# A change to a kernel

A Trainium2 kernel in raw Bass. Each change is traced through the code before it is run; then its result is given, and at the end why.

## The inputs

From the reference program:

~~~python
D_MODEL = 1024
BATCH = 1
SEQ = 512
DEPTH = 2
DEC_BATCH = 8
DEC_SEQ = 16
PAST_LEN = 512
CHUNK = 64
N_EVEN = (DEPTH + 1) // 2
N_ODD = DEPTH // 2
HEAD_DIM = 64
MIX_WIDTH = D_MODEL
FOX_WIDTH = MIX_WIDTH // 2
FOX_HEADS = FOX_WIDTH // HEAD_DIM
RW_WIDTH = MIX_WIDTH - FOX_WIDTH
RW_HEADS = RW_WIDTH // HEAD_DIM
W_LORA = 64
A_LORA = 64
G_LORA = 128
FOX_COLS = 3 * FOX_WIDTH + FOX_HEADS
RW_OFF_W = 3 * RW_WIDTH
RW_OFF_A = RW_OFF_W + W_LORA
RW_OFF_G = RW_OFF_A + A_LORA
RW_COLS = RW_OFF_G + G_LORA
EVEN_IN = FOX_COLS + RW_COLS
Q_BLOCK = 128
GM_CHUNK = 128
GM_GROUPS = 8
GM_WIDTH = D_MODEL
GM_GDIM = GM_WIDTH // GM_GROUPS
D_FF = 2816
FFN_RES_SCALE = 0.5
RMS_EPS = 1e-6
LN_EPS = 1e-5
GN_EPS = 64e-5
kernel_name = 'fox_rwkv7_gmlp_streaming_step'
~~~

The reference program's inputs, by name, type and shape:

~~~text
x_prompt: float32 [1, 512, 1024]
x_sample: float32 [8, 16, 1024]
cache_fox_k: float32 [1, 8, 512, 8, 64]
cache_fox_v: float32 [1, 8, 512, 8, 64]
cache_fox_logf: float32 [1, 8, 512, 8]
state_rwkv: float32 [1, 8, 8, 64, 64]
state_rwkv_shift: float32 [1, 8, 1, 1792]
norm_g: float32 [2, 6, 1024]
ffn_w_in: float32 [2, 2, 1024, 5632]
ffn_w_out: float32 [2, 2, 2816, 1024]
even_w_in: float32 [1, 1024, 3336]
fox_bf: float32 [1, 8]
rw_mu: float32 [1, 1792]
rw_w0: float32 [1, 512]
rw_w2: float32 [1, 64, 512]
rw_a0: float32 [1, 512]
rw_a2: float32 [1, 64, 512]
rw_g2: float32 [1, 128, 512]
rw_kk: float32 [1, 512]
rw_ka: float32 [1, 512]
rw_rk: float32 [1, 8, 64]
rw_ln_g: float32 [1, 512]
rw_ln_b: float32 [1, 512]
even_w_out: float32 [1, 1024, 1024]
gm_w_in: float32 [1, 1024, 2048]
gm_ln_g: float32 [1, 1024]
gm_ln_b: float32 [1, 1024]
gm_w_s: float32 [1, 8, 128, 128]
gm_b_s: float32 [1, 8, 128]
gm_w_out: float32 [1, 1024, 1024]
~~~

## The kernel

This version passes the check below. Parts that the changes do not touch are left out, as marked.

~~~python
import math
from contextlib import ExitStack
import concourse.bass as bass
from concourse import mybir
F32 = mybir.dt.float32
F32R = mybir.dt.float32r
ALU = mybir.AluOpType
ACT = mybir.ActivationFunctionType
AX = mybir.AxisListType.X
P = 128
D = 1024
KD = D // P
SEQ = 512
NSEQ, NEW = 8, 16
TT = SEQ // P + NSEQ * NEW // P
TOK = TT * P
# ... lines 17 to 20 left out
OUT_N = D // 512
FOXH, HEAD = 8, 64
# ... lines 23 to 27 left out
EVEN_BANKS = (4, 5, 6, 7, 0)
ODD_BANKS = (1, 2, 3, 4, 5)
# ... lines 30 to 37 left out
    at, out = 0, {}
# ... lines 39 to 43 left out
RW_DVE = {
    "first": """
        thrk pad kkr+ sig_g+ e+ scan+ ka+ kmod+ floor+ rbar+ khat+ p_end+ kk+ abar+ kka+ bhat+ bonus+ gb0+ gb1+ q_first+ q_unit+
    """.split(),
    "prompt": """
        gk0 gk1 lo-- kkr+ sig_g+ tn2 qn2 e+ scan+ yc- tn3 qn3 ka+ kmod+ tn4 qn4 rbar+ khat+ floor+
        tn5 qn5 p_end+ qn6 yn- kk+ abar+ kka+ bhat+ u0 bonus+ gb0+ sadd0 s0 gb1+ u1 q_first+ q_unit+
# ... lines 51 to 58 stand in the diff
    "first": """
        tanh_w+ tanh_g+ kk_sq+ sig_w+ sig_a+ ts0 ts1 p+ p_inv+ gate+ ts2 ts3 log+ inverse+
    """.split(),
    "prompt": """
        tanh_w+ tanh_g+ t_first hi-- b_tok k_tok v_tok a_tok y1a2 y1b2 sig_w+ G y1a3 y1b3 sig_a+
        kk_sq+ gate+ y1a4 y1b4 y_sq- p+ p_inv+ y1a5 y1b5 log+ y_log- y1a6 y1b6 y_inverse- inverse+ W
        u0 y_affine- u1 yt0 yt1
# ... lines 66 to 72 stand in the diff
    "first": """
        lora_wa+ lora_g+ ts0 ts1 norm+ ts2 ts3 bonus+ gram_b+
    """.split(),
    "prompt": """
        q_turn gram_k turn_b turn_k turn_v turn_a y1a2 y1b2 lora_wa+ tn2 qn2 G lora_g+ y1a3 y1b3
        mean- tn3 qn3 y1a4 y1b4 tn4 qn4 y1a5 y1b5 norm+ var- tn5 qn5 y1a6 y1b6 KV0 KV1 qn6 U W bonus+
        WS0 YB0 gram_b+ BU0 YA0 WS1 YB1 BU1 YA1
# ... lines 80 to 86 stand in the diff
    "first": """
        rk+ lt2+
    """.split(),
# ... lines 90 to 97 left out
    at, n = {}, 0
# ... lines 99 to 107 left out
def before(stage, what):
    total = 0
    for name, counts in STAGES.items():
        if name == stage:
            return total
        total += counts[what]
    raise KeyError(stage)
def build(nc, io):
    ctx = ExitStack()
    with ctx:
        def sb(name, shape, dt=F32):
            return ctx.enter_context(nc.sbuf_tensor(name, shape, dt))
        def sem(name):
            return ctx.enter_context(nc.semaphore(name))
        x = sb("x", [P, TT, D])
        y = sb("y", [P, TT, D])
        act_hi = sb("act_hi", [P, KD, TOK], F32R)
        act_lo = sb("act_lo", [P, KD, TOK], F32R)
# ... lines 126 to 128 left out
        with ExitStack() as states:
            state_raw, streams_state = (states.enter_context(nc.sbuf_tensor(n, [P, 4, NSEQ, HEAD], F32))
# ... lines 131 to 157 left out
        with ExitStack() as even:
            def eb(name, shape, dt=F32):
                return even.enter_context(nc.sbuf_tensor(name, shape, dt))
# ... lines 161 to 164 left out
            with ExitStack() as fox:
                def fb(name, shape, dt=F32):
                    return fox.enter_context(nc.sbuf_tensor(name, shape, dt))
# ... lines 168 to 184 left out
            with ExitStack() as wkv:
                def wb(name, shape, dt=F32):
                    return wkv.enter_context(nc.sbuf_tensor(name, shape, dt))
                rw_const = wb("rw_const", [P, RWC_N - 2 * 512])
                lora_wa, lora_g = wb("lora_wa", [P, 512]), wb("lora_g", [P, 512])
                tanh_w, sig_g = wb("tanh_w", [P, P]), wb("sig_g", [P, P])
# ... lines 191 to 200 stand in the diff
                return odd.enter_context(nc.sbuf_tensor(name, shape, F32))
            u_cols = ob("u_cols", [P, KD, TOK])
            ws, ws_t = ob("ws", [P, KD, P]), ob("ws_t", [P, KD, P])
            ws_new, ws_new_t = ob("ws_new", [P, KD, P]), ob("ws_new_t", [P, KD, P])
# ... lines 205 to 228 left out
        two_heads, eye, stream_rows = (rwc[n] for n in ("two_heads", "eye", "stream_rows"))
# ... lines 230 to 242 left out
        b_tok, k_tok, v_tok, a_tok = (xn_buf[:, 512 * i:512 * i + 512] for i in range(4))
        raw0, raw1 = (pair_raw[i][:, :, :].rearrange("p k c -> p (k c)") for i in range(2))
        G, u_tok, bT, kT = raw0[:, 0:512], raw0[:, 512:1024], raw1[:, 0:512], raw1[:, 512:1024]
        u_state, y_state = t0, t1
        rwflat = rw[:, :, :].rearrange("p i c -> p (i c)")
        state_out = rwflat[:, 0:2048].rearrange("p (j s k) -> p j s k", j=4, s=NSEQ)
        spread_u, spread_v = (rwflat[:, 4096 + 2048 * i:6144 + 2048 * i].rearrange("p (h s v) -> p h s v", h=8, s=4)
                              for i in range(2))
        ps = ctx.enter_context(nc.psum_tensor("ps", [P, 8, 512], F32))
# ... lines 252 to 260 left out
        s_row_raw = [sem("row_raw0"), sem("row_raw1")]
        s_row_hi = sem("row_hi_written")
        s_row_lo = sem("row_lo_written")
        s_row_mm = sem("row_products")
        s_out = sem("outputs_summed")
        s_evict = sem("outputs_read")
# ... lines 267 to 278 left out
        s_store, s_rsp = sem("y_stored"), sem("prompt_state_stored")
# ... lines 280 to 289 left out
        s_rwd, s_rwa, s_rwe, s_rwp = (sem(f"rw_{n}_steps") for n in ("dve", "act", "pe", "pool"))
# ... lines 291 to 295 left out
        s_early, s_ub, s_ug, s_gu = (sem(n) for n in ("early_rows_loaded", "u_times_bias", "u_times_gain", "gain_part"))
# ... lines 297 to 314 left out
        def sp_pair(sp, n, src_of):
            for c in range(2):
                sp.wait_ge(s_pair_lo[c], n + 1)
                sp.dma_start(pair_raw[c][:, :, :], src_of(c)).then_inc(s_pair_raw[c], 16)
# ... lines 319 to 328 stand in the diff
            act.activation(pair_hi[c][:, :, :], pair_raw[c][:, :, :], ACT.Copy).then_inc(s_pair_hi[c], 1)
        def dve_split_pair(dve, c, n):
# ... lines 331 to 333 left out
        def ring(base):
            return 2 if base == before("even_in", 1) else RING
        def act_split_row(act, i, base, half_base):
            n = ring(base)
            raw = early(i, base)
# ... lines 339 to 348 stand in the diff
        def dve_split_row(dve, i, base):
            n = ring(base)
            dve.wait_ge(s_row_hi, base + i + 1)
            raw = early(i, base)
            if raw is None:
                raw = row_raw[i % 2][:, :]
            dve.tensor_tensor(row_lo[i % n][:, :], raw, row_hi[i % n][:, :].bitcast(F32),
                              ALU.subtract).then_inc(s_row_lo, 1)
# ... lines 357 to 386 left out
        def split_ahead(eng, split, n):
            for c in range(2):
                split(eng, c, n)
        def row_products(pe, kt, base, left_hi, left_lo, g, k, t):
            i, bank = g * kt + k, (ODD_BANKS if g % 2 else EVEN_BANKS)[t]
            n = ring(base)
            for w, a in ((row_hi, left_hi), (row_hi, left_lo), (row_lo, left_hi)):
                mm = pe.matmul(ps[:, bank, :], a[:, k, t * P:(t + 1) * P], w[i % n][:, :],
                               start=(k == 0 and w is row_hi and a is left_hi),
                               stop=(k == kt - 1 and w is row_lo))
            if t == TT - 1:
                mm.then_inc(s_row_mm, 1)
            elif k == kt - 1:
                mm.then_inc(s_out, 1)
# ... lines 401 to 409 stand in the diff
                    for t in range(TT):
                        if k == 0 and g % 2 == 0 and t == 0:
                            pe.wait_ge(s_evict, (group_base + g) * TT + 1)
                        if k == 0 and g == 0 and t == TT - 1 and pairs_read is not None:
                            for h in range(2):
                                pe.wait_ge(s_pair_read[h], pairs_read)
                        if k == 0 and g % 2 == 1 and t == 3:
                            pe.wait_ge(s_evict, (group_base + g - 1) * TT + 3)
                        products(g, k, t)
                if by_row < kt:
                    for t in range(TT):
                        for k in range(by_row, kt):
                            if t == 0:
                                pe.wait_ge(s_row_lo, base + g * kt + k + 3)
                            if t >= 2 and k == by_row + 4 and m < NORMS:
                                if t == 2:
                                    pe.wait_ge(s_evict, (group_base + g) * TT + 1)
                                pe_turn(pe, m, t - 2)
                            products(g, k, t)
        def wait_output(eng, g, t, kt, base, group_base):
            if t < TT - 1:
                eng.wait_ge(s_out, (group_base + g) * (TT - 1) + t + 1)
            else:
                eng.wait_ge(s_row_mm, base + (g + 1) * kt)
        def splits_and_outputs(kt, groups, split, evict, last=True, first=0):
# ... lines 435 to 445 left out
        LOAD_AHEAD, SPLIT_AHEAD = 8, 4
        def first_pair_of(stage, c=0):
            n = before(stage, 0) + c * FF_K
            if stage == "even_in":
                src = lambda half: ew_in[:, :, half * P:(half + 1) * P]
            elif stage == "gm_in":
                src = lambda half: gm_in.rearrange("(k p) n -> p k n", p=P)[:, :, half * P:(half + 1) * P]
            else:
                f = int(stage[-1])
                w_in = io["ffn_w_in"][f // 2, f % 2].rearrange("(k p) n -> p k n", p=P)
                src = lambda half: w_in[:, :, c * FF_K * P + half * D_FF:c * FF_K * P + half * D_FF + P]
            return lambda sp: sp_pair(sp, n, src)
# ... lines 458 to 469 left out
        def pe_ffn(pe, f, m, m_next):
            for c in range(FF_CHUNKS):
                n0, r0, _, g0 = ffn_counts(f"ffn{f}", c)
# ... lines 473 to 483 left out
        def act_ffn(act, f, m):
            for c in range(FF_CHUNKS):
                n0, r0, h0, g0 = ffn_counts(f"ffn{f}", c)
# ... lines 487 to 508 left out
        def dve_ffn(dve, f):
            for c in range(FF_CHUNKS):
                n0, r0, h0, g0 = ffn_counts(f"ffn{f}", c)
# ... lines 512 to 534 left out
                def evict(g, t):
                    wait_output(dve, g, t, FF_K, r0, g0)
                    bank = (ODD_BANKS if g % 2 else EVEN_BANKS)[t]
                    dst = y[:, t, g * 512:(g + 1) * 512]
                    if c == 0:
                        dve.tensor_copy(dst, ps[:, bank, :]).then_inc(s_evict, 1)
                    else:
                        dve.wait_ge(s_evict, g0 * TT + 1)
                        dve.tensor_tensor(dst, dst, ps[:, bank, :], ALU.add).then_inc(s_evict, 1)
# ... lines 544 to 546 left out
        def act_norm_halves(act, m, groups):
            act.activation(warm[:, :], eps[:, 0:1], ACT.Sqrt)
            first = 10 * (m - 1)
            for t in range(TT):
                act.wait_ge(s_evict, (groups - 2) * TT + t + 2)
                if first + t:
                    act.wait_ge(s_sq[0], first + t)
                act.activation(squares[0][:, 0:512], y[:, t, 0:512], ACT.Square,
                               accum_out=stat[:, 0, t:t + 1]).then_inc(s_sq[0], 1)
# ... lines 556 to 583 left out
        def act_norm(act, m, scale, groups):
            first = 10 * (m - 1)
# ... lines 586 to 672 left out
        def sp_norm_gains(sp, m):
            layer, i = divmod(m, 3)
            if m:
                pl, pi = divmod(m - 1, 3)
                if m > 1:
                    sp.wait_ge(s_yg[0], 5 * (m - 1))
                    sp.wait_ge(s_yg[1], 5 * (m - 1))
                sp.dma_start(g_post[:, :], io["norm_g"][pl, 2 * pi + 1:2 * pi + 2, :].broadcast_to([P, D]))\
                  .then_inc(s_gpost, 16)
            if m < NORMS:
                if m:
                    sp.wait_ge(s_xn, 5 * m)
                sp.dma_start(g_pre[:, :], io["norm_g"][layer, 2 * i:2 * i + 1, :].broadcast_to([P, D]))\
                  .then_inc(s_gpre, 16)
# ... lines 687 to 1061 left out
        def pe_streams(pe):
# ... lines 1063 to 1087 left out
            def scores(b):
# ... lines 1089 to 1097 left out
                pe.matmul(ps[:, 5, 0:P], sel_all[:, b, :], c_all[:, SEQ:TOK], start=False, stop=False,
                          skip_group_check=True)
                pe.matmul(ps[:, 5, 0:P], ident[:, :], new_mask[:, b, :], start=False, stop=True,
                          skip_group_check=True).then_inc(s_sc2, 1)
# ... lines 1102 to 1226 left out
        def pool_streams(pool):
# ... lines 1228 to 1231 left out
            for h in range(2):
                rows = slice(64 * h, 64 * h + 64)
# ... lines 1234 to 1247 left out
        def head(j, h):
            return slice(P * j + HEAD * h, P * j + HEAD * h + HEAD)
        def part(n):
            return slice(HEAD * n, HEAD * n + HEAD)
# ... lines 1252 to 1257 left out
        def centred(X):
            return (t6, t7) if X == LAST else (yc, ysq)
# ... lines 1260 to 1263 left out
        V, A, E, L = (step_counts(steps) for steps in (RW_DVE, RW_ACT, RW_PE, RW_POOL))
# ... lines 1265 to 1267 left out
            def step(ins, name):
                assert next(names) == name, name
                ins.then_inc(signal, 1)
            return step
        DECAY = 0.5 * math.exp(-0.5)
        LAST = TT - 1
        def sp_rwkv_loads(sp):
# ... lines 1275 to 1280 left out
            sp.dma_start(lora_g[:, :], io["rw_g2"][0]).then_inc(s_rwc, 16)
            for j in range(4):
                for h in range(2):
# ... lines 1284 to 1293 stand in the diff
                else:
# ... lines 1295 to 1300 stand in the diff
            step(act.activation(sig_g[:, :], mixed(X, 13, 14)[:, 0, :], ACT.Tanh, scale=0.5), "tanh_g+")
        def act_kk_square(act, X, step):
            act.wait_ge(s_rwd, V["kkr", X])
            step(act.activation(t7, t6, ACT.Square), "kk_sq+")
        def act_sigmoid(act, X, step, i):
            act.wait_ge(s_rwe, E["lora_wa", X])
# ... lines 1307 to 1316 left out
        def act_gate(act, X, step):
            act.wait_ge(s_rwe, E["lora_g", X])
# ... lines 1319 to 1557 left out
        def pe_var(pe, X, step, bank):
            pe.wait_ge(s_rwa, A["y_sq", X])
            step(pe.matmul(ps[:, bank, :], two_heads, centred(X)[1], start=True, stop=True), "var-")
# ... lines 1561 to 1574 left out
        def pe_chunk(pe, X, step, c):
            g = 2 * X + c
            S = state[g % 2]
# ... lines 1578 to 1604 left out
            for src, keys in ((v_tok, gK), (u_tok, gB[X % 2])):
                for j, h, hh in each_head():
                    mm = pe.matmul(ps[part(h), 6 + c, part(j)],
                                   src[part(c), head(j, h)] if src is v_tok else src[part(c), part(hh)],
                                   keys[part(c), hh, 64:128], start=False, stop=(j == 3 and src is u_tok),
                                   skip_group_check=True)
# ... lines 1611 to 1617 left out
        def pe_rwkv_tile(pe, X):
# ... lines 1619 to 1636 left out
            if X:
                pe.wait_ge(s_rwa, A["gate", X + 1])
# ... lines 1639 to 1649 left out
        def pe_rwkv_streams(pe):
# ... lines 1651 to 1653 left out
            pe.wait_ge(s_rwd, V["s1", X - 1])
            pe.wait_ge(s_rwa, A["k_tok", X])
# ... lines 1656 to 1670 left out
            pe.wait_ge(s_rwa, A["ts3", -1])
            pe.wait_ge(s_rwa, A["prompt_state", X])
            pe.wait_ge(s_rwa, A["W", X])
            for q in range(NSEQ):
                for j, h, hh in each_head():
                    at = 4 * 512 + 256 * j + 2 * NEW * q
# ... lines 1677 to 1683 stand in the diff
                for c in range(2):
                    mm = pe.matmul(ps[part(c), h, part(j)], F4(u_state)[part(h), j, part(c)], ident[part(h), part(h)],
                                   start=False, stop=(j == 3), skip_group_check=True)
# ... lines 1687 to 1693 stand in the diff
                        mm = pe.matmul(ps[part(h), 6 + c, part(j)],
                                       src[part(c), head(j, h)] if src is v_tok else src[part(c), part(hh)],
# ... lines 1696 to 1733 stand in the diff
            if X > 1:
                act_y_hi(act, X - 2, step, "hi--")
            for bank, name, dst in ((4, "b", b_tok), (5, "k", k_tok), (6, "v", v_tok), (7, "a", a_tok)):
                act.wait_ge(s_rwe, E[f"turn_{name}", X])
                step(act.activation(dst, ps[:, bank, :], ACT.Copy), f"{name}_tok")
        def act_y1(act, X, step, lv):
            for i, name in enumerate("ab"):
                act.wait_ge(s_rwe, E[f"y1{name}{lv}", X])
                step(act.activation(y1[:, 256 * i:256 * i + 256], ps[:, i, 0:256], ACT.Copy), f"y1{name}{lv}")
        def act_G(act, X, step):
            act.wait_ge(s_rwe, E["G", X])
            step(act.activation(G, ps[:, 7, :], ACT.Copy), "G")
        def act_W(act, X, step):
            act.wait_ge(s_rwe, E["W", X])
            step(act.activation(ar[X % 2][:, :, 0, :].rearrange("p j (c t) -> p c j t", c=2),
                                ps[:, 2:4, 0:256].rearrange("p c (j t) -> p c j t", j=4), ACT.Copy), "W")
        def act_u(act, X, step, c):
            act.wait_ge(s_rwe, E[f"WS{c}", X])
            step(act.activation(u_tok[part(c), 0:256], ps[part(c), 0, 0:256], ACT.Copy), f"u{c}")
        def act_yt(act, X, step, c):
            act.wait_ge(s_rwe, E[f"YA{c}", X])
            if X:
                act.wait_ge(s_rwd, V["yc", X - 1])
            step(act.activation(F4(y_t)[:, :, part(c)], ps[:, 6 + c, 0:256].rearrange("p (j t) -> p j t", j=4), ACT.Copy),
                 f"yt{c}")
        def act_y_square(act, X, step, name):
            act.wait_ge(s_rwd, V["yc", X])
            step(act.activation(centred(X)[1], centred(X)[0], ACT.Square), name)
        def act_y_log(act, X, step, bank, tail):
            act.wait_ge(s_rwe, E["var", X])
            step(act.activation(centred(X)[1], ps[:, bank, :], ACT.Ln, bias=eps[:, 2:3], scale=1 / HEAD), "y_log" + tail)
        def act_y_root(act, X, step, tail):
            act.wait_ge(s_rwa, A["y_log", X])
            step(act.activation(centred(X)[1], centred(X)[1], ACT.Exp, scale=-0.5), "y_inverse" + tail)
        def act_y_affine(act, X, step, name):
            act.wait_ge(s_rwd, V["yn", X])
# ... lines 1770 to 1773 left out
        def act_y_hi(act, X, step, name):
            act.wait_ge(s_rwd, V["y_gate", X])
# ... lines 1776 to 1806 left out
        def act_rwkv_streams(act):
# ... lines 1808 to 1810 left out
            act.wait_ge(s_rwe, E["prompt_state", X])
            step(act.activation(prompt_state[:, :], ps[:, 5, 0:256], ACT.Copy), "prompt_state")
            act_y1(act, X, step, 2)
            act_y1(act, X, step, 3)
# ... lines 1815 to 1838 stand in the diff
            dve.wait_ge(s_rwe, E["gram_b", X])
            step(dve.tensor_tensor(gB[X % 2][:, 4 * h:4 * h + 4, :], F4(ps[:, 2 + h, :]),
                                   same(rwc["tril_s" if X == LAST else "tril_p"], 4), ALU.mult), f"gb{h}+")
# ... lines 1842 to 1846 left out
        def dve_gram_k(dve, X, step):
            dve.wait_ge(s_rwe, E["gram_k", X])
# ... lines 1849 to 1851 left out
        def dve_tn(dve, X, step, lv):
            dve.wait_ge(s_rwe, E[f"tn{lv}", X])
# ... lines 1854 to 1858 left out
        def dve_qn(dve, X, step, lv):
            dve.wait_ge(s_rwe, E[f"qn{lv}", X])
            dve.wait_ge(s_rwd, V["q_unit" if lv == 2 else f"qn{lv - 1}", X])
            step(dve.tensor_tensor(q_inv, q_inv, ps[:, 3, :], ALU.add), f"qn{lv}")
        def dve_yc(dve, X, step, bank, name):
            dve.wait_ge(s_rwe, E["mean", X])
            if 0 < X < LAST:
                dve.wait_ge(s_rwa, A["hi", X - 1])
                dve.wait_ge(s_rwd, V["lo", X - 1])
            step(dve.scalar_tensor_tensor(out=centred(X)[0], in0=ps[:, bank, :], scalar=-1 / HEAD, in1=y_t,
                                          op0=ALU.mult, op1=ALU.add), name)
        def dve_yn(dve, X, step, name):
            dve.wait_ge(s_rwa, A["y_inverse", X])
            dve.wait_ge(s_rwd, V["yc", X])
            step(dve.tensor_tensor(centred(X)[0], centred(X)[0], centred(X)[1], ALU.mult), name)
        def dve_y_bonus(dve, X, step, name):
            dve.wait_ge(s_rwa, A["y_affine", X])
            dve.wait_ge(s_rwd, V["bonus", X])
            step(dve.tensor_tensor(centred(X)[0], centred(X)[0], bonus[X % 3][:, :], ALU.add), name)
        def dve_y_gate(dve, X, step, name):
            dve.wait_ge(s_rwd, V["y_bonus", X])
            step(dve.tensor_tensor(centred(X)[0], centred(X)[0], gate[X % 3][:, :], ALU.mult), name)
        def dve_lo(dve, X, step, name):
            dve.wait_ge(s_rwd, V["y_gate", X])
            dve.wait_ge(s_rwa, A["hi", X])
            step(dve.tensor_tensor(act_lo[:, 4:8, columns_of(X)], F4(centred(X)[0]), act_hi[:, 4:8, columns_of(X)].bitcast(F32),
                                   ALU.subtract), name)
# ... lines 1886 to 1937 left out
        def dve_rwkv_streams(dve):
# ... lines 1939 to 1941 left out
            dve_lo(dve, X - 2, step, "lo--")
            for lv in (2, 3):
                dve_tn(dve, X, step, lv)
# ... lines 1945 to 1989 stand in the diff
            return stream_rows.rearrange("p (o s u) -> p o s u", o=1, u=1).broadcast_to([P, n, 4, HEAD])
        def pool_lt(pool, X, step, lv):
            pool.wait_ge(s_rwd, V["q_unit" if lv == 2 else "gb1", X])
            if lv > 3:
                pool.wait_ge(s_rwe, E[f"y1b{lv - 2}", X])
            if lv == 2 and X:
                pool.wait_ge(s_rwe, E["y1b6", X - 1])
# ... lines 1997 to 2019 left out
        def sp_mixer_out(sp, stage, w, load_next, first=0, last=OUT_N * KD, ahead=LOAD_AHEAD):
            r0 = before(stage, 1)
            for i in range(first, last):
                n, k = i // KD, i % KD
                if i == OUT_N * KD - ahead:
                    load_next(sp)
                sp_row(sp, i, r0, r0 // 2, w[k * P:(k + 1) * P, n * 512:(n + 1) * 512])
        def pe_mixer_out(pe, stage, m, first=0):
            pe_rows(pe, KD, OUT_N, before(stage, 1), before(stage, 2), act_hi, act_lo, lambda k: None, m, first)
        def act_mixer_out(act, stage, m, first=0):
            r0 = before(stage, 1)
            for i in range(first, OUT_N * KD):
                act_split_row(act, i, r0, r0 // 2)
                if i == KD + 3:
                    act_norm_halves(act, m, before(stage, 2) + OUT_N)
                if i == OUT_N * KD - SPLIT_AHEAD:
                    split_ahead(act, act_split_pair, before(stage, 0))
        def dve_mixer_out(dve, stage, first=0):
            r0, g0 = before(stage, 1), before(stage, 2)
            def evict(g, t):
                wait_output(dve, g, t, KD, r0, g0)
                bank = (ODD_BANKS if g % 2 else EVEN_BANKS)[t]
                dve.tensor_copy(y[:, t, g * 512:(g + 1) * 512], ps[:, bank, :]).then_inc(s_evict, 1)
            def split(i):
                dve_split_row(dve, i, r0)
                if i == OUT_N * KD - SPLIT_AHEAD:
                    split_ahead(dve, dve_split_pair, before(stage, 0))
            splits_and_outputs(KD, OUT_N, split, evict, last=False, first=first)
            return lambda t: evict(OUT_N - 1, t)
        N_GPAIR = STAGES["gm_in"][0]
        GROUPS = D // P
        HEAD_ROWS, AHEAD = 5, 7
# ... lines 2052 to 2060 stand in the diff
            sp.wait_ge(s_evict, g0 * TT + 1)
            with sp.Fori(1, N_GPAIR) as j:
                sp_pair(sp, n0 + j, lambda c: w[:, :, bass.ds(j * 256 + c * P, P)])
            sp.dma_start(ws[:, :, :], io["gm_w_s"][0].rearrange("g t s -> t g s")).then_inc(s_gm, 16)
# ... lines 2065 to 2071 left out
            sp.dma_start(ln_g[:, :], io["gm_ln_g"].broadcast_to([P, D])).then_inc(s_gm, 16)
            sp.dma_start(ln_b[:, :], io["gm_ln_b"].broadcast_to([P, D])).then_inc(s_gm, 16)
            for i in range(OUT_N * KD):
# ... lines 2075 to 2082 stand in the diff
            sp.dma_start(io["gv_s"][0].rearrange("s t d -> (s t) d"), v_new).then_inc(s_new_v, 16)
            sp.wait_ge(s_glo, TT)
            first_pair_of("ffn3")(sp)
# ... lines 2086 to 2088 left out
        def pe_gmlp(pe):
            n0, r0, g0 = (before("gm_in", i) for i in range(3))
# ... lines 2091 to 2107 left out
            def prepare(k):
                if k == 0:
                    pe.wait_ge(s_gm, 16 * spatial_loads)
                    turn_spatial(ws, 1, range(GROUPS)).then_inc(s_wt, 1)
                elif k == 1:
                    turn_spatial(ws_new, 3, range(4)).then_inc(s_wt, 1)
# ... lines 2114 to 2173 left out
        def act_gmlp(act):
            n0, r0, g0 = (before("gm_in", i) for i in range(3))
# ... lines 2176 to 2189 left out
            def evict(g, t):
                wait_output(act, g, t, KD, r0, g0)
                act.activation(y[:, t, g * 512:(g + 1) * 512], ps[:, (ODD_BANKS if g % 2 else EVEN_BANKS)[t], :],
                               ACT.Gelu, accum_out=ln_stat[:, g, t:t + 1]).then_inc(s_evict, 1)
# ... lines 2194 to 2209 left out
            def hi(t):
# ... lines 2211 to 2244 left out
        def dve_gmlp(dve):
            n0, r0, g0 = (before("gm_in", i) for i in range(3))
# ... lines 2247 to 2250 left out
            def rows(*which):
                for i in which:
                    dve_split_row(dve, i, r0)
# ... lines 2254 to 2290 left out
            def mean(t):
# ... lines 2292 to 2314 left out
            def lo(t):
# ... lines 2316 to 2348 left out
            dve.tensor_tensor(v_new, v_new, ln_b[:, :], ALU.add).then_inc(s_v_new, 1)
# ... lines 2350 to 2354 left out
        def _(sp):
# ... lines 2356 to 2359 left out
            first_pair_of("ffn0")(sp)
            sp_norm_gains(sp, 1)
            sp_ffn(sp, 0, first_pair_of("even_in"))
# ... lines 2363 to 2372 stand in the diff
            sp_ffn(sp, 1, first_pair_of("ffn2"))
            sp_norm_gains(sp, 4)
            sp_ffn(sp, 2, first_pair_of("gm_in"))
            sp_norm_gains(sp, 5)
# ... lines 2377 to 2388 left out
        def _(pool):
# ... lines 2390 to 2396 left out
            pool.affine_select(out=ident[:, :], in_=ident[:, :], compare_op=ALU.not_equal, fill=1.0,
                               base=0, pattern=[[-1, P]], channel_multiplier=1).then_inc(s_const, 1)
# ... lines 2399 to 2408 left out
            pool.memset(ws_new[:, :, :], 0.0).then_inc(s_ws0, 1)
# ... lines 2410 to 2412 left out
        def _(act):
            act.sem_inc(s_pair_read[0], 1)
# ... lines 2415 to 2419 left out
            act_streams(act)
            act_rwkv_first(act)
# ... lines 2422 to 2430 stand in the diff
            act_ffn(act, 2, 4)
            act_norm(act, 4, 0.5, before("gm_in", 2))
            act_gmlp(act)
            act_mixer_out(act, "gm_out", 5, AHEAD)
# ... lines 2435 to 2439 left out
        def _(dve):
            dve.sem_inc(s_pair_lo[0], 1)
            dve.sem_inc(s_pair_lo[1], 1)
            dve.sem_inc(s_pair_read[1], 1)
            dve.sem_inc(s_hid_lo, 1)
            dve.sem_inc(s_row_lo, 2)
            dve.sem_inc(s_evict, 1)
            dve_first_norm(dve)
            dve_norm(dve, 1, 0.5, dve_ffn(dve, 0))
            dve_even_in(dve)
            dve_prompt(dve)
            dve_streams(dve)
# ... lines 2452 to 2459 stand in the diff
            dve_norm(dve, 5, 1, dve_mixer_out(dve, "gm_out", AHEAD))
            dve.wait_ge(s_new_v, 16)
            dve_norm(dve, 6, 0.5, dve_ffn(dve, 3))
        @block.tensor
        def _(pe):
            pe.sem_inc(s_pair_mm[0], 1)
            pe.sem_inc(s_pair_mm[1], 1)
# ... lines 2467 to 2474 left out
            for X in range(4):
                pe_rwkv_tile(pe, X)
# ... lines 2477 to 2483 stand in the diff
            pe_mixer_out(pe, "gm_out", 5, HEAD_ROWS)
            pe_ffn(pe, 3, 5, 6)
OUTS = {"y_prompt": (1, SEQ, D), "y_sample": (NSEQ, NEW, D), "fk_p": (1, 1, SEQ, FOXH, HEAD),
# ... lines 2487 to 2527 left out
    arrays, io = {}, {}
    for name, a in given.items():
        arrays[f"in_{name}_dram"] = a
        io[name] = nc.dram_tensor(f"in_{name}_dram", a.shape, _mybir.dt.from_np(a.dtype), kind="ExternalInput").ap()
    for i, (name, shape) in enumerate(OUTS.items()):
        io[name] = nc.dram_tensor(f"out_{i}_dram", shape, _mybir.dt.float32, kind="ExternalOutput").ap()
# ... lines 2534 to 2536 left out
~~~

## The check

Each version is built for the chip and then run in the instruction-level simulator with its race detector on. The run must end, and the outputs must be finite and agree with the reference within bounds. A version can fail by a data race, a semaphore race, a deadlock, NaN or inf, wrong values, a read of memory that it has not written, or a refusal by the build. The simulator fills memory that was never written with NaN and refuses most reads of bytes that still belong to an earlier tile.

## Change 1, to the kernel above

~~~diff
--- before.py
+++ after.py
@@ -51,8 +51,8 @@
         sadd1 s1 y_bonus- y_gate-
     """.split(),
     "streams": """
-        gk0 gk1 lo-- tn2 qn2 tn3 qn3 yc- qn4 y0 u spread yn- yt y_bonus- yc y_gate- sadd0 s0 lo- yn
-        sadd1 s1 y_bonus sadd2 s2 y_gate sadd3 s3 lo so1 so3
+        gk0 gk1 lo-- tn2 qn2 tn3 qn3 yc- qn4 y0 u yt spread yc yn- y_bonus- y_gate- yn sadd0 s0 lo- y_bonus
+        sadd1 s1 y_gate lo sadd2 s2 sadd3 s3 so1 so3
     """.split(),
 }
 RW_ACT = {
@@ -66,7 +66,7 @@
     """.split(),
     "streams": """
         t_first hi-- b_tok k_tok v_tok a_tok prompt_state y1a2 y1b2 y1a3 y1b3 G y1a4 y1b4 y_sq- W uST
-        y_log- y_inverse- u y_affine- y_sq hi- y_log y_inverse y_affine hi so0 so2
+        u y_log- y_inverse- y_sq y_affine- y_log y_inverse hi- y_affine hi so0 so2
     """.split(),
 }
 RW_PE = {
@@ -80,7 +80,7 @@
     """.split(),
     "streams": """
         q_turn gram_k turn_b turn_k turn_v turn_a prompt_state y1a2 y1b2 tn2 qn2 G y1a3 y1b3 tn3 qn3
-        mean- y1a4 y1b4 qn4 U W ra var- UT Y mean su0 su1 var su2 su3 so0 so1 so2 so3
+        mean- y1a4 y1b4 qn4 U W ra var- UT Y mean var su0 su1 su2 su3 so0 so1 so2 so3
     """.split(),
 }
 RW_POOL = {
@@ -191,10 +191,12 @@
                 thrk = wb("two_heads_rk", [P, 4, P])
                 ar = [wb(f"ar{i}", [P, 4, 2, P]) for i in range(2)]
                 state = [wb(f"state{i}", [P, 256]) for i in range(2)]
-                gB_odd = wb("gB_odd", [P, 8, P])
-                gate = [wb(f"gate{i}", [P, 512]) for i in range(3)]
-                bonus = [wb(f"bonus{i}", [P, 512]) for i in range(3)]
                 p_end = [wb(f"p_end{i}", [P, 4 * NSEQ]) for i in range(2)]
+                gate = [wb("gate0", [P, 512])]
+                wb("to_rows_2_and_3", [P, 428])
+                gB_odd, gate2, bonus2 = wb("gB_odd", [P, 8, P]), wb("gate2", [P, 512]), wb("bonus2", [P, 512])
+                gate += [wb("gate1", [P, 512]), gate2]
+                bonus = [wb("bonus0", [P, 512]), wb("bonus1", [P, 512]), bonus2]
                 y_t, yc, ysq = (wb(n, [P, 512])[:, :] for n in ("y_t", "yc", "ysq"))
         with ExitStack() as odd:
             def ob(name, shape):
@@ -319,10 +321,17 @@
         def sp_row(sp, i, base, half_base, src):
             if early(i, base) is not None:
                 return
-            sp.wait_ge(s_row_lo, base + (i - 3 if 6 <= i < 8 and base in early_rows else i + 1))
+            last = i - 2 if early(i - 2, base) is None else i - 6
+            sp.wait_ge(s_row_lo, base + last + 3)
             sp.dma_start(row_raw[i % 2][:, :], src).then_inc(s_row_raw[i % 2], 16)
+        early_rows = {}
         def early(i, base):
-            return early_rows[base][i - 2] if base in early_rows and 2 <= i < 6 else None
+            return early_rows[base].get(i) if base in early_rows else None
+        def sp_early_rows(sp, base, rows, src_of):
+            if rows[0] > 2:
+                sp.wait_ge(s_row_lo, base + rows[0] - 7 + 3 + 3)
+            for i in rows:
+                sp.dma_start(early(i, base), src_of(i)).then_inc(s_early, 16)
         def act_split_pair(act, c, n):
             act.wait_ge(s_pair_raw[c], (n + 1) * 16)
             act.wait_ge(s_pair_mm[c], n + 1)
@@ -339,10 +348,10 @@
             if raw is None:
                 raw = row_raw[i % 2][:, :]
                 act.wait_ge(s_row_raw[i % 2], (half_base + i // 2 + 1) * 16)
-                if i < 2 and base in early_rows:
-                    act.sem_inc(s_row_raw[i], 32)
-            elif i == 2:
-                act.wait_ge(s_early, 16 * 4)
+                if i in (0, 1, 7, 8) and base in early_rows:
+                    act.sem_inc(s_row_raw[i % 2], 32)
+            elif i in (2, 9):
+                act.wait_ge(s_early, 16 * (8 * list(early_rows).index(base) + (4 if i == 2 else 8)))
             if base + i >= n:
                 act.wait_ge(s_row_mm, base + max(0, i - n + 1))
             act.activation(row_hi[i % n][:, :], raw, ACT.Copy).then_inc(s_row_hi, 1)
@@ -401,9 +410,9 @@
         def pe_rows(pe, kt, groups, base, group_base, left_hi, left_lo, left_ready, m=None, first=0, pairs_read=None):
             def products(g, k, t):
                 row_products(pe, kt, base, left_hi, left_lo, g, k, t)
-            for g in range(groups):
+            for g in range(first // kt, groups):
                 by_row = kt - TAIL if m is not None and g == groups - 1 else kt
-                for k in range(first if g == 0 else 0, by_row):
+                for k in range(first % kt if g == first // kt else 0, by_row):
                     pe.wait_ge(s_row_lo, base + g * kt + k + 3)
                     if g == 0:
                         left_ready(k)
@@ -1284,10 +1293,25 @@
                     sp.dma_start(state_raw[part(h), j, :, :], io["state_rwkv"][0, :, 2 * j + h].rearrange("s v k -> v s k"))\
                       .then_inc(s_st, 16)
         def sp_rwkv(sp):
+            r0 = before("even_out", 1)
+            def even_out_row(i):
+                return row_of(io["even_w_out"][0], i)
+            def rows(*which):
+                for i in which:
+                    sp_row(sp, i, r0, r0 // 2, even_out_row(i))
+            rows(0, 1)
+            sp.wait_ge(s_rwe, E["ts3", -1])
+            sp_early_rows(sp, r0, range(2, 6), even_out_row)
             sp.wait_ge(s_rwa, A["prompt_state", LAST])
             for h in range(2):
                 sp.dma_start(io["rs_p"][0, 0].rearrange("(p h) v k -> h v p k", h=2)[h],
                              prompt_state[part(h), :].rearrange("p (j k) -> p j k", j=4)).then_inc(s_rsp, 16)
+            rows(6, 7)
+            sp_early_rows(sp, r0, range(9, 13), even_out_row)
+            rows(8, 13)
+            sp.wait_ge(s_rwe, E["su0", LAST])
+            first_pair_of("ffn1")(sp)
+            rows(14)
             for j in range(4):
                 if j % 2:
                     sp.wait_ge(s_rwd, V[f"so{j}", LAST])
@@ -1295,6 +1319,9 @@
                     sp.wait_ge(s_rwa, A[f"so{j}", LAST])
                 for h in range(2):
                     store(sp, io["rs_s"][0, :, 2 * j + h].rearrange("s v k -> v s k"), state_out[part(h), j, :, :])
+                if j == 1:
+                    rows(15)
+            sp_norm_gains(sp, 2)
         p_kk, p_ka, p_rk, p_lng, p_lnb = (par[:, a:a + 4] for a in range(14, 34, 4))
         def act_tanhs(act, X, step):
             step(act.activation(tanh_w[0:64, :], mixed(X, 12, 13)[0:64, 0, :], ACT.Tanh), "tanh_w+")
@@ -1677,7 +1704,7 @@
                     mm = pe.matmul(flat[part(h), at:at + 2 * NEW], streams_state[part(h), j, q, :],
                                    ar[X % 2][part(h), j, :, NEW * q:NEW * q + NEW], start=True, stop=True)
             step(mm, "ra")
-            pe_var(pe, X - 1, step, 7)
+            pe_var(pe, X - 1, step, 2)
             pe.wait_ge(s_rwa, A["uST", X])
             pe.wait_ge(s_rwe, E["U", X])
             for j, h, hh in each_head():
@@ -1687,7 +1714,6 @@
             step(mm, "UT")
             pe.wait_ge(s_rwa, A["u", X])
             pe.wait_ge(s_rwd, V["u", X])
-            pe.wait_ge(s_rwa, A["y_log", X - 1])
             for src, keys in ((v_tok, gK), (u_tok, gB[X % 2])):
                 for j, h, hh in each_head():
                     for c in range(2):
@@ -1696,38 +1722,62 @@
                                        keys[part(c), hh, 64:128], start=(j == 0 and src is v_tok),
                                        stop=(j == 3 and src is u_tok), skip_group_check=True)
             step(mm, "Y")
+            r0 = before("even_out", 1)
+            def rows(k, tiles=range(TT)):
+                pe.wait_ge(s_row_lo, r0 + k + 3)
+                for t in tiles:
+                    row_products(pe, KD, r0, act_hi, act_lo, 0, k, t)
+            pe.wait_ge(s_rwd, V["y0", X])
+            pe.wait_ge(s_evict, before("even_out", 2) * TT + 1)
+            rows(0, (0, 1))
             pe.wait_ge(s_rwd, V["yt", X])
-            step(pe.matmul(ps[:, 2, :], two_heads, y_t, start=True, stop=True), "mean")
+            step(pe.matmul(ps[:, 3, :], two_heads, y_t, start=True, stop=True), "mean")
+            rows(0, (2, 3, 4))
+            pe.wait_ge(s_rwa, A["y_sq", X])
+            step(pe.matmul(ps[:, 1, :], two_heads, centred(X)[1], start=True, stop=True), "var")
             def state_update(j):
-                bank = (4, 0, 6, 4)[j]
-                if j == 0:
-                    pe.wait_ge(s_rwd, V["y0", X])
-                if j == 3:
-                    pe.wait_ge(s_rwd, V["sadd0", X])
                 pe.wait_ge(s_rwp, L["spread_u", X])
                 pe.wait_ge(s_rwd, V["spread", X])
                 for w, values in ((k_tok, spread_v), (b_tok, spread_u)):
                     for h in range(2):
                         for c in range(2):
-                            mm = pe.matmul(ps[part(h), bank + c, 0:256], w[part(c), head(j, h)],
+                            mm = pe.matmul(ps[part(h), SU_BANK[j], 256 * c:256 * c + 256], w[part(c), head(j, h)],
                                            values[part(c), 4 * h + j, :, :].rearrange("p s v -> p (s v)"),
-                                           start=(w is k_tok), stop=(w is b_tok))
+                                           start=(w is k_tok and c == 0), stop=(w is b_tok and c == 1),
+                                           skip_group_check=True)
                 step(mm, f"su{j}")
-            state_update(0)
-            state_update(1)
-            pe.wait_ge(s_rwa, A["y_sq", X])
-            step(pe.matmul(ps[:, 3, :], two_heads, centred(X)[1], start=True, stop=True), "var")
-            state_update(2)
-            state_update(3)
-            for j in range(4):
-                bank = (2, 3, 0, 1)[j]
+            def state_turn(j):
                 pe.wait_ge(s_rwd, V[f"s{j}", X])
-                pe.wait_ge(s_rwa, A["y_log", X])
                 for s in range(NSEQ):
                     for h in range(2):
-                        mm = pe.matmul(ps[part(h), bank, part(s)], streams_state[part(h), j, s, :],
+                        mm = pe.matmul(ps[part(h), SO_BANK[j], part(s)], streams_state[part(h), j, s, :],
                                        ident[part(h), part(h)], start=True, stop=True)
                 step(mm, f"so{j}")
+            rows(1)
+            pe.wait_ge(s_rwa, A["y_log", X - 1])
+            state_update(0)
+            rows(2)
+            pe.wait_ge(s_rwd, V["yc", X])
+            state_update(1)
+            rows(3)
+            pe.wait_ge(s_rwd, V["lo", X])
+            rows(4)
+            pe.wait_ge(s_rwa, A["y_log", X])
+            state_update(2)
+            rows(5)
+            pe.wait_ge(s_rwd, V["sadd0", X])
+            state_update(3)
+            pe.wait_ge(s_rwd, V["sadd1", X])
+            state_turn(0)
+            rows(6)
+            pe.wait_ge(s_rwd, V["sadd2", X])
+            state_turn(1)
+            pe.wait_ge(s_rwd, V["sadd3", X])
+            state_turn(2)
+            rows(7)
+            pe.wait_ge(s_rwa, A["so0", X])
+            state_turn(3)
+        SU_BANK, SO_BANK = (2, 3, 1, 2), (3, 1, 2, 3)
         def act_tokens(act, X, step):
             act.wait_ge(s_rwe, E["q_turn", X])
             step(act.activation(t_inv, ps[:, 2, :], ACT.Copy), "t_first")
@@ -1815,24 +1865,41 @@
             act_G(act, X, step)
             act_y1(act, X, step, 4)
             act_y_square(act, X - 1, step, "y_sq-")
+            r0 = before("even_out", 1)
+            def rows(*which):
+                for i in which:
+                    act_split_row(act, i, r0, r0 // 2)
+            act.wait_ge(s_rwe, E["y1b3", X])
+            act.wait_ge(s_rwd, V["y_gate", X - 2])
+            rows(0, 1, 2, 3)
             act_W(act, X, step)
             act.wait_ge(s_rwe, E["ra", X])
             step(act.activation(u_state.rearrange("p (j q t) -> p j q t", j=4, q=NSEQ), from_states(0), ACT.Copy), "uST")
-            act_y_log(act, X - 1, step, 7, "-")
-            act_y_root(act, X - 1, step, "-")
             act.wait_ge(s_rwe, E["UT", X])
             step(act.activation(u_tok[:, 0:256], ps[:, 0, 0:256], ACT.Copy), "u")
+            act_y_log(act, X - 1, step, 2, "-")
+            act_y_root(act, X - 1, step, "-")
+            act_y_square(act, X, step, "y_sq")
             act_y_affine(act, X - 1, step, "y_affine-")
-            act_y_square(act, X, step, "y_sq")
+            act_y_log(act, X, step, 1, "")
+            act_y_root(act, X, step, "")
             act_y_hi(act, X - 1, step, "hi-")
-            act_y_log(act, X, step, 3, "")
-            act_y_root(act, X, step, "")
             act_y_affine(act, X, step, "y_affine")
             act_y_hi(act, X, step, "hi")
-            for j in (0, 2):
+            def state(j):
                 act.wait_ge(s_rwe, E[f"so{j}", X])
-                step(act.activation(state_out[:, j, :, :], ps[:, (2, 0)[j // 2], :]
+                step(act.activation(state_out[:, j, :, :], ps[:, SO_BANK[j], :]
                                     .rearrange("p (s k) -> p s k", s=NSEQ), ACT.Copy), f"so{j}")
+            act.wait_ge(s_rwd, V["lo", X])
+            rows(*range(4, 12))
+            state(0)
+            rows(12, 13)
+            state(2)
+            rows(14)
+            act.wait_ge(s_rsp, 32)
+            act_norm_halves(act, 2, before("even_out", 2) + OUT_N)
+            rows(15)
+            split_ahead(act, act_split_pair, before("even_out", 0))
         def from_states(a):
             return flat[:, 4 * 512:6 * 512].rearrange("p (j q a t) -> p j q a t", j=4, q=NSEQ, a=2)[:, :, :, a, :]
         def dve_gram_b(dve, X, step, h):
@@ -1945,45 +2012,63 @@
                 dve_qn(dve, X, step, lv)
             dve_yc(dve, X - 1, step, 7, "yc-")
             dve_qn(dve, X, step, 4)
+            r0, g0 = before("even_out", 1), before("even_out", 2)
+            def rows(*which):
+                for i in which:
+                    dve_split_row(dve, i, r0)
+            rows(0, 1, 2, 3)
             dve.wait_ge(s_rwa, A["uST", X])
             step(dve.tensor_copy(y_state.rearrange("p (j q t) -> p j q t", j=4, q=NSEQ), from_states(1)), "y0")
             dve.wait_ge(s_rwe, E["UT", X])
             step(dve.tensor_copy(u_tok[:, 256:512], ps[:, 1, 0:256]), "u")
-            dve.wait_ge(s_rwd, V["u", X])
-            step(dve.tensor_tensor(spread_u[:, 4:8, :, :], over_streams(u_tok[:, 256:512], 4), streams_mask(4), ALU.mult),
-                 "spread")
-            dve_yn(dve, X - 1, step, "yn-")
             dve.wait_ge(s_rwe, E["Y", X])
             step(dve.tensor_tensor(F4(y_t).rearrange("p j (c t) -> p c j t", c=2),
                                    F4(y_state).rearrange("p j (c t) -> p c j t", c=2),
                                    ps[:, 6:8, 0:256].rearrange("p c (j t) -> p c j t", j=4), ALU.add), "yt")
-            dve_y_bonus(dve, X - 1, step, "y_bonus-")
+            dve.wait_ge(s_rwd, V["u", X])
+            step(dve.tensor_tensor(spread_u[:, 4:8, :, :], over_streams(u_tok[:, 256:512], 4), streams_mask(4), ALU.mult),
+                 "spread")
             def state_add(j):
-                bank = (4, 0, 6, 4)[j]
                 S = streams_state[:, j, :, :]
                 dve.wait_ge(s_rwe, E[f"su{j}", X])
-                step(dve.tensor_tensor(S.rearrange("p (c q) v -> p c q v", c=2), S.rearrange("p (c q) v -> p c q v", c=2),
-                                       ps[:, bank:bank + 2, 0:256].rearrange("p c (q v) -> p c q v", q=4), ALU.add),
+                step(dve.tensor_tensor(S, S, ps[:, SU_BANK[j], :].rearrange("p (s v) -> p s v", s=NSEQ), ALU.add),
                      f"sadd{j}")
                 dve.wait_ge(s_rwd, V[f"sadd{j}", X])
                 step(dve.tensor_tensor(S, S, p_end[X % 2][:, NSEQ * j:NSEQ * j + NSEQ]
                                        .rearrange("p (s o) -> p s o", o=1).broadcast_to([P, NSEQ, HEAD]), ALU.mult),
                      f"s{j}")
-            dve_yc(dve, X, step, 2, "yc")
+            def state_out_of(j):
+                dve.wait_ge(s_rwe, E[f"so{j}", X])
+                step(dve.tensor_copy(state_out[:, j, :, :], ps[:, SO_BANK[j], :].rearrange("p (s k) -> p s k", s=NSEQ)),
+                     f"so{j}")
+            def evict(g, t):
+                wait_output(dve, g, t, KD, r0, g0)
+                bank = (ODD_BANKS if g % 2 else EVEN_BANKS)[t]
+                dve.tensor_copy(y[:, t, g * 512:(g + 1) * 512], ps[:, bank, :]).then_inc(s_evict, 1)
+            dve_yc(dve, X, step, 3, "yc")
+            dve_yn(dve, X - 1, step, "yn-")
+            dve_y_bonus(dve, X - 1, step, "y_bonus-")
             dve_y_gate(dve, X - 1, step, "y_gate-")
+            dve_yn(dve, X, step, "yn")
             state_add(0)
             dve_lo(dve, X - 1, step, "lo-")
-            dve_yn(dve, X, step, "yn")
+            dve_y_bonus(dve, X, step, "y_bonus")
             state_add(1)
-            dve_y_bonus(dve, X, step, "y_bonus")
+            dve_y_gate(dve, X, step, "y_gate")
+            dve_lo(dve, X, step, "lo")
+            rows(*range(4, 10))
             state_add(2)
-            dve_y_gate(dve, X, step, "y_gate")
+            rows(10, 11)
             state_add(3)
-            dve_lo(dve, X, step, "lo")
-            for j in (1, 3):
-                dve.wait_ge(s_rwe, E[f"so{j}", X])
-                step(dve.tensor_copy(state_out[:, j, :, :], ps[:, (3, 1)[j // 2], :]
-                                     .rearrange("p (s k) -> p s k", s=NSEQ)), f"so{j}")
+            rows(12)
+            state_out_of(1)
+            rows(13)
+            for t in range(TT):
+                evict(0, t)
+            state_out_of(3)
+            rows(14, 15)
+            split_ahead(dve, dve_split_pair, before("even_out", 0))
+            return lambda t: evict(1, t)
         def over_streams(a, n):
             return a.rearrange("p (h o v) -> p h o v", h=n, o=1).broadcast_to([P, n, 4, HEAD])
         def streams_mask(n):
@@ -2052,9 +2137,15 @@
         FIRST, SECOND = range(0, 3), range(3, TT)
         spatial_loads = 4 + 2 * NSEQ
         gm_in = io["gm_w_in"][0]
-        early_rows = {before("gm_out", 1): [a[:, :, :].rearrange("p k c -> p (k c)")[:, 512 * h:512 * h + 512]
-                                            for a in (ws, ws_new) for h in range(2)]}
+        even_early = [state_raw[:, j, :, :].rearrange("p s v -> p (s v)") for j in range(4)]
+        early_rows[before("even_out", 1)] = {i + n: a for i, a in enumerate(even_early) for n in (2, 9)}
+        gm_early = [a[:, :, :].rearrange("p k c -> p (k c)")[:, 512 * h:512 * h + 512] for a in (ws, ws_new) for h in range(2)]
+        early_rows[before("gm_out", 1)] = {i + n: a for i, a in enumerate(gm_early) for n in (2, 9)}
         v_new = u_cols[:, :, :].rearrange("p k c -> p (k c)")[:, 0:D]
+        def row_of(w, i):
+            return w[i % KD * P:(i % KD + 1) * P, i // KD * 512:(i // KD + 1) * 512]
+        def gm_out_row(i):
+            return row_of(io["gm_w_out"][0], i)
         def sp_gmlp(sp):
             n0, r0, g0 = (before("gm_in", i) for i in range(3))
             w = gm_in.rearrange("(k p) n -> p k n", p=P)
@@ -2075,8 +2166,7 @@
                 n, k = i // KD, i % KD
                 if i == 13:
                     sp.wait_ge(s_wt, 3)
-                    for e, raw in enumerate(early_rows[before("gm_out", 1)], 2):
-                        sp.dma_start(raw, io["gm_w_out"][0][e * P:(e + 1) * P, 0:512]).then_inc(s_early, 16)
+                    sp_early_rows(sp, before("gm_out", 1), range(2, 6), gm_out_row)
                 sp_row(sp, i, r0, r0 // 2, gm_in[k * P:(k + 1) * P, D + n * 512:D + (n + 1) * 512])
         def sp_new_v_and_first_pair(sp):
             sp.wait_ge(s_v_new, 1)
@@ -2363,10 +2453,7 @@
             sp_even_in(sp)
             sp_even_outputs(sp)
             sp_streams(sp)
-            sp_mixer_out(sp, "even_out", io["even_w_out"][0], None, 0, 2)
             sp_rwkv(sp)
-            sp_norm_gains(sp, 2)
-            sp_mixer_out(sp, "even_out", io["even_w_out"][0], first_pair_of("ffn1"), 2)
             sp.wait_ge(s_rsp, 32)
             sp.wait_ge(s_store, sum(stores))
             sp_norm_gains(sp, 3)
@@ -2422,9 +2509,6 @@
             for X in range(4):
                 act_rwkv_tile(act, X)
             act_rwkv_streams(act)
-            act.wait_ge(s_rsp, 32)
-            act.wait_ge(s_rwd, V["so3", 4])
-            act_mixer_out(act, "even_out", 2)
             act_norm(act, 2, 1, before("ffn1", 2))
             act_ffn(act, 1, 3)
             act_norm(act, 3, 0.5, before("ffn2", 2))
@@ -2452,8 +2536,7 @@
             dve_rwkv_first(dve)
             for X in range(4):
                 dve_rwkv_tile(dve, X)
-            dve_rwkv_streams(dve)
-            dve_norm(dve, 2, 1, dve_mixer_out(dve, "even_out"))
+            dve_norm(dve, 2, 1, dve_rwkv_streams(dve))
             dve_norm(dve, 3, 0.5, dve_ffn(dve, 1))
             dve_norm(dve, 4, 0.5, dve_ffn(dve, 2))
             dve_gmlp(dve)
@@ -2477,7 +2560,7 @@
             pe_rwkv_streams(pe)
             pe.wait_ge(s_rwa, A["so2", 4])
             pe.wait_ge(s_rwd, V["so3", 4])
-            pe_mixer_out(pe, "even_out", 2)
+            pe_mixer_out(pe, "even_out", 2, KD)
             pe_ffn(pe, 1, 2, 3)
             pe_ffn(pe, 2, 3, 4)
             pe_gmlp(pe)
~~~

### Trace

1. Hunks in order.
 - RW_DVE, RW_ACT, RW_PE "streams": step orders change (yt, yc, yn, u, var, y_sq moved).
 - wkv allocation: gB_odd, gate2, bonus2 placed after a 428-column pad; gate and bonus lists rebuilt.
 - `sp_row`, `early`, `sp_early_rows`: new waits on `s_row_lo`; early rows become a dict; `s_early` DMAs.
 - `act_split_row`: `s_row_raw` increments at i in (0, 1, 7, 8); `s_early` waits at 2 and 9.
 - `pe_rows`: starts at `first // kt`.
 - `sp_rwkv`: loads even_out rows, first ffn1 pair, gains.
 - `pe_rwkv_streams`: var- to bank 2, mean to 3, var to 1, su in banks 2,3,1,2, so in 3,1,2,3, even_out group 0 interleaved.
 - `act_rwkv_streams`, `dve_rwkv_streams`: the same interleaving, with evictions of group 0.
 - `early_rows` contents for even_out and gm_out; `sp_gmlp` loads by `sp_early_rows(..., range(2, 6), ...)`.
 - SP, ACT, DVE and PE programs: the old even_out calls removed; PE gets first=KD.

2. Step orders. Streams DVE issues yc-, qn4, y0, u, yt, spread, yc, yn-, y_bonus-, y_gate-, yn, sadd0, s0, lo-, y_bonus, sadd1, s1, y_gate, lo, sadd2, s2, sadd3, s3, so1, so3. That is the new list. ACT: y_sq-, W, uST, u, y_log-, y_inverse-, y_sq, y_affine-, y_log, y_inverse, hi-, y_affine, hi, so0, so2: matches. PE: ra, var-, UT, Y, mean, var, su0..su3, so0..so3: matches. The `assert` holds.

3. `sp_row` slot reuse. A base without early rows gives last = i-2 and a wait of base+i+1, the old value. With early rows: i=6 gives last 0, wait base+3; i=7 gives 1; i=8 gives 6; i=13 gives 7; i=14 gives 8; i=15 gives 13. With the preset `dve.sem_inc(s_row_lo, 2)`, base+last+3 means row `last` has been subtracted, and so both readers of that raw slot are done. Closed.

4. `s_row_raw` counts. Slot 0, in units of 16: row 0 gives 1, increment 2, row 6 gives 4 (wait 4), row 8 gives 5 (wait 5), increment 2, row 14 gives 8 (wait 8). Slot 1: row 1 gives 1, +2, row 7 gives 4, +2, row 13 gives 7 (wait 7), row 15 gives 8. Closed by the list (0, 1, 7, 8).

5. Early rows of even_out. Buffers are the four `state_raw[:, j]`. The first load waits `E["ts3", -1]`, the turn of the state tiles. The second waits `base + 9 - 7 + 3 + 3` = base+8, which is row 5 subtracted; all four buffers have been read. ACT waits 64 at i=2 and 128 at i=9, index 0. Eight DMAs give 128. Closed, apart from what else lies at the addresses of state_raw, which the omitted allocation lines decide.

6. PSUM in the streams. var- goes to bank 2 after `A["W"]`. Rows 0 for t=0,1 go to banks 4,5 after `V["y0"]`, which itself waits uST; both readers of those banks are done. mean goes to bank 3 after yt; rows for t=2,3,4 use banks 6,7,0: 6,7 were read by yt, 0 by ACT "u", which PE waited on. var in bank 1 follows `V["u"]`. su0 (bank 2) waits y_log-; su1 (bank 3) waits yc; su2 (bank 1) waits y_log; su3 (bank 2) waits sadd0; so0 (3) sadd1; so1 (1) sadd2; so2 (2) sadd3; so3 (3) A so0. All readers precede.

7. su accumulation: start only on k_tok with c=0. The Trainium skill's PSUM page says the first flag clears the whole bank's bits in the written quadrants, so c=1 overwrites on clear bits and b_tok adds. h=0 and h=1 are different quadrants. Closed.

8. Waits among engines in the streams tail. DVE does rows(12), so1, rows(13), evictions, so3. ACT rows 12 and 13 wait `s_row_mm` at base+13-n and base+14-n. PE issues only rows 0 to 7 before `pe.wait_ge(s_rwd, V["so3", 4])`, so at most base+8. Does row 13 wait on row 8, which waits on so3, which comes after rows(13) on DVE? That needs n below 6. RING's value is in a line left out, so this stays open; it would be a deadlock.

9. Evictions of group 0: `wait_output` needs rows 0..7 on PE, which precede so3's turn. `act_norm_halves` waits g0*TT+t+2, met by evict(0, t). Later PE products of group 1 start at `first // kt` = 1, with k from 0. Closed.

10. Early rows of gm_out. `early_rows[before("gm_out", 1)] = {i + n: a for i, a in enumerate(gm_early) for n in (2, 9)}` has keys 2,3,4,5 and 9,10,11,12. Who loads 9..12? `sp_gmlp` calls `sp_early_rows(sp, before("gm_out", 1), range(2, 6), gm_out_row)`: four DMAs. The only other callers of this new function are the two in `sp_rwkv`, for even_out. `sp_mixer_out` goes through `sp_row`, whose `if early(i, base) is not None: return` skips rows 9 to 12. The function name is new, so no unchanged omitted line can call it.

11. The wait of ACT. `act_mixer_out(act, "gm_out", 5, AHEAD)` runs i = 7..15. At i=7 and 8 it takes row_raw and adds 32. At i=9 early is not None and `elif i in (2, 9)` gives `16 * (8 * 1 + 8)` = 256, since even_out was inserted first and gm_out has index 1. Increments to `s_early`: 8*16 = 128 from even_out and 4*16 = 64 from gm_out, 192 in total. Could an omitted unchanged line add 64? The old code waited 16*4 for exactly its four loads, and the replaced loop was their source. The i=2 wait of gm_out is 16*(8+4) = 192, which agrees with this total and leaves nothing for 256.

12. Consequence. ACT stops at row 9 of gm_out. `row_hi` 9 is never written, and DVE waits at `s_row_hi` base+10. SP passes rows 9..12 and reaches row 13, which waits only on row 7, then row 14 on row 8, then row 15 on row 13, which never comes. No engine can issue the missing loads.

13. Ranking. The even_out path closes on the printed lines, with state_raw's neighbours and RING unseen. The unmet 256 is certain on every schedule, and the possible ring fault of step 8 would have the same form. The forecast is a hang: the gm_out rows 9 to 12 were named early rows but no DMA loads them.

Verdict before the run: it deadlocks (chance of passing: 3 in 100).

### Result

The version failed with a data race.

~~~text
PsumBankConflict: PSUM bank conflict (core 0): PE WRITE(ps) and the earlier PE WRITE(ps) both use PSUM bank 2, partitions 0-31, and nothing orders them: the earlier instruction is PE instruction #7056 and engine PE is only synchronized with PE instructions through #7030. PSUM collision: two Tensor Engine matmuls from different row tiles (stationary operands at SBUF partitions 0 and 64, tiling mode 64x64) write the same PSUM bank quadrant (partitions 0-63 and 0-63) without ordering. The PE array runs different row tiles of one tiling mode concurrently; on trn2 this is NRT error 1004 (PSUM_COLLISION) at 4 or more fp32 columns per matmul and silently wrong sums at 1-2 columns.
Prior Instruction I-11912 :  PE Matmult wait:S[rw_dve_steps]>=192 out=[dt.float32@ps_set+1024:[[4096, 64], [1, 256]]] in=[dt.float32@rw_set+6144:[[8960, 64], [1, 256]], dt.float32@xn_buf_set+512:[[2048, 64], [1, 64]]] start_tensor_calc=True stop_tensor_calc=False tile_size=(64, 64) tile_position=(0, 0) 
Current Instruction I-11913 :  PE Matmult out=[dt.float32@ps_set+1280:[[4096, 64], [1, 256]]] in=[dt.float32@rw_set+579584:[[8960, 64], [1, 256]], dt.float32@xn_buf_set+131584:[[2048, 64], [1, 64]]] start_tensor_calc=False stop_tensor_calc=False tile_size=(64, 64) tile_position=(64, 0) 
~~~

## Trying a fix

Both instructions write PSUM bank 2. I-11912 has k_tok rows 0 to 63, h=0, c=0 and columns 0 to 255; I-11913 has c=1, rows 64 to 127 and columns 256 to 511. Both write partitions 0-63 from row tiles 0 and 64. The old `bank + c` kept these tiles apart; the new `ps[part(h), SU_BANK[j], 256 * c:256 * c + 256]` joins them with no wait, for every j. Step 7 checked only the bits. Banks 4, 5, 6, 7 and 0 hold even_out sums, so a completion wait between the c halves is cheaper than new banks. state_turn pairs each row tile with its own quadrants. Separately, steps 10 to 12 stand: gm_out rows 9 to 12 need their second loads, or `s_early` stays at 192 below 256.

~~~diff
--- before.py
+++ after.py
@@ -81,5 +81,5 @@
     "streams": """
         q_turn gram_k turn_b turn_k turn_v turn_a prompt_state y1a2 y1b2 tn2 qn2 G y1a3 y1b3 tn3 qn3
-        mean- y1a4 y1b4 qn4 U W ra var- UT Y mean var su0 su1 su2 su3 so0 so1 so2 so3
+        mean- y1a4 y1b4 qn4 U W ra var- UT Y mean var sh0 su0 sh1 su1 sh2 su2 sh3 su3 so0 so1 so2 so3
     """.split(),
 }
@@ -1739,7 +1739,10 @@
                 pe.wait_ge(s_rwp, L["spread_u", X])
                 pe.wait_ge(s_rwd, V["spread", X])
-                for w, values in ((k_tok, spread_v), (b_tok, spread_u)):
-                    for h in range(2):
-                        for c in range(2):
+                for c in range(2):
+                    if c:
+                        step(mm, f"sh{j}")
+                        pe.wait_ge(s_rwe, E[f"sh{j}", X])
+                    for w, values in ((k_tok, spread_v), (b_tok, spread_u)):
+                        for h in range(2):
                             mm = pe.matmul(ps[part(h), SU_BANK[j], 256 * c:256 * c + 256], w[part(c), head(j, h)],
                                            values[part(c), 4 * h + j, :, :].rearrange("p s v -> p (s v)"),
@@ -2109,4 +2112,6 @@
                 if i == OUT_N * KD - ahead:
                     load_next(sp)
+                if i == 9:
+                    sp_early_rows(sp, r0, range(9, 13), lambda e: row_of(w, e))
                 sp_row(sp, i, r0, r0 // 2, w[k * P:(k + 1) * P, n * 512:(n + 1) * 512])
         def pe_mixer_out(pe, stage, m, first=0):
~~~

The last c=0 matmul now signals sh0 to sh3, and PE waits before row tile 64 writes the bank. The first k_tok matmul per quadrant still clears the bits, so c=1 overwrites its clear columns and su0 to su3 keep their meaning. The gm_out loads raise `s_early` from 192 to 256, after row 5 frees the buffers. Risks are the left-out step_counts parser, the unseen gm_out caller, RING below 6, and memory shared with state_raw or the norm buffers. Chance of passing: 62 in 100.

The patched version passed the check.

The patched version passed, so the race is gone; it was not run on a chip. The wait on `sh{j}` orders the two row tiles and cures the conflict, at the price of their overlap in each update; one bank per update stays. The loads placed in `sp_mixer_out` assume that a left-out line calls it for gm_out. Both edits ran together, so the pass does not prove that the second was needed.

## Why change 1 failed

The rule goes by bank and quadrant, not by columns, and queue order on PE does not meet it for different row tiles of one tiling mode. It stands in the message and in the Trainium skill's PSUM page, which reports error 1004 at 4 or more fp32 columns. These matmuls have 256, so error 1004 would be expected on a chip (not run).

Before the change each row tile had a bank of its own within an update, and `state_update(3)`, which took bank 4 again, waited for `sadd0`.

The trace in hindsight. Step 7 went wrong: it examined only the start flags and the quadrants of h, then wrote "Closed." It never asked what c does to the operands, although `w[part(c), head(j, h)]` stands beside `SU_BANK[j]`. Step 6 likewise checked banks only against readers.

The fault of steps 10 to 12 rests on the printed lines, but no run showed it: the race stopped the first run, and the patched version already had the loads. Step 13 ranked it first without weighing that even_out executes earlier, and its statement that the even_out path closes on the printed lines is false, since the row-tile conflict lies in that path.

Step 8's possible deadlock is not borne out: the patched version passed with `state_turn(3)` after `rows(7)` on PE and `rows(13)` before `state_out_of(3)` on DVE.

To carry over. When a change packs matmul outputs from several PSUM banks into one, list for each matmul the tiling mode, the start partition of its stationary operand and its output bank and quadrant; different row tiles of one tiling mode must not share a bank and quadrant unordered, even at disjoint columns.
